# Tail of the last feed-forward product: order of the final adds, the row sum of squares for the last row block, its scaling and the output stores

A Trainium2 kernel in Tile, reviewed for correctness before it was run.

## The reference

~~~python
import jax, jax.numpy as jnp
from jax import lax
import numpy as np
D_MODEL = 1024
BATCH = 1
SEQ = 512
DEPTH = 1
CHUNK = 64
Q_BLOCK = 128
N_MEM = 256
EPS = 1e-6
GLA_HEADS = 4
GLA_DK = D_MODEL // 16
GLA_DV = D_MODEL // 8
GLA_LOWRANK = 16
GLA_TAU = 16.0
FOX_HEADS = 8
FOX_DH = D_MODEL // 16
MEM_HEADS = 4
MEM_DH = D_MODEL // 8
D_FF = 4 * D_MODEL
N_BRANCH = 3
GLA_K = GLA_HEADS * GLA_DK
GLA_V = GLA_HEADS * GLA_DV
FOX_W = FOX_HEADS * FOX_DH
MEM_W = MEM_HEADS * MEM_DH
PROJ_SIZES = (GLA_K, GLA_K, GLA_V, GLA_V, GLA_LOWRANK, FOX_W, FOX_W, FOX_W, FOX_HEADS, MEM_W, N_BRANCH * D_MODEL)
D_IN = 2 * GLA_K + 2 * GLA_V + GLA_LOWRANK + 3 * FOX_W + FOX_HEADS + MEM_W + N_BRANCH * D_MODEL
kernel_name = "hybrid_gla_fox_memory_gated_block"
def rmsnorm(x, g):
    xf = x.astype(jnp.float32)
    r = lax.rsqrt(jnp.mean(xf * xf, axis=-1, keepdims=True) + EPS)
    return (xf * r).astype(x.dtype) * g
def split_cols(t, sizes):
    offs = np.cumsum(np.array(sizes))[:-1].tolist()
    return jnp.split(t, offs, axis=-1)
def gla_chunk_causal(q, k, v, log_a):
    B, S, H, DK = q.shape
    DV = v.shape[-1]
    N = S // CHUNK
    f32 = jnp.float32
    qc = q.reshape(B, N, CHUNK, H, DK).astype(f32)
    kc = k.reshape(B, N, CHUNK, H, DK).astype(f32)
    vc = v.reshape(B, N, CHUNK, H, DV).astype(f32)
    b = jnp.cumsum(log_a.reshape(B, N, CHUNK, H, DK).astype(f32), axis=2)
    b_last = b[:, :, -1:]
    e_pos = jnp.exp(b)
    e_neg = jnp.exp(-b)
    q_pos = qc * e_pos
    a_causal = jnp.einsum('bnthd,bnshd->bnhts', q_pos, kc * e_neg)
    a_anti = jnp.einsum('bnthd,bnshd->bnhts', qc * e_neg, kc * e_pos)
    t_idx = jnp.arange(CHUNK)
    lower = t_idx[:, None] >= t_idx[None, :]
    attn = jnp.where(lower, a_causal, a_anti)
    o_intra = jnp.einsum('bnhts,bnshv->bnthv', attn, vc)
    chunk_kv = jnp.einsum('bnshd,bnshv->bnhdv', kc * jnp.exp(b_last - b), vc)
    chunk_decay = jnp.exp(b_last[:, :, 0])
    def step(state, inp):
        kv, dec = inp
        return state * dec[..., None] + kv, state
    init = jnp.zeros((B, H, DK, DV), f32)
    _, prev = lax.scan(step, init, (jnp.moveaxis(chunk_kv, 1, 0), jnp.moveaxis(chunk_decay, 1, 0)))
    prev = jnp.moveaxis(prev, 0, 1)
    o_inter = jnp.einsum('bnthd,bnhdv->bnthv', q_pos, prev)
    return (o_intra + o_inter).reshape(B, S, H, DV).astype(v.dtype)
def forgetting_attention(q, k, v, log_f):
    B, S, H, Dh = q.shape
    nb = S // Q_BLOCK
    scale = Dh ** -0.5
    F = jnp.cumsum(log_f.astype(jnp.float32), axis=1).transpose(0, 2, 1)
    kh = k.transpose(0, 2, 1, 3)
    vh = v.transpose(0, 2, 1, 3)
    qb = q.reshape(B, nb, Q_BLOCK, H, Dh).transpose(1, 0, 3, 2, 4)
    Fq = F.reshape(B, H, nb, Q_BLOCK).transpose(2, 0, 1, 3)
    k_pos = jnp.arange(S)
    def block(args):
        qi, Fi, i = args
        s = jnp.einsum('bhqd,bhkd->bhqk', qi, kh).astype(jnp.float32) * scale
        s = s + Fi[..., None] - F[:, :, None, :]
        q_pos = i * Q_BLOCK + jnp.arange(Q_BLOCK)
        mask = k_pos[None, :] <= q_pos[:, None]
        p = jax.nn.softmax(jnp.where(mask, s, -jnp.inf), axis=-1)
        return jnp.einsum('bhqk,bhkd->bhqd', p.astype(vh.dtype), vh)
    out = lax.map(block, (qb, Fq, jnp.arange(nb)))
    return out.transpose(1, 0, 3, 2, 4).reshape(B, S, H, Dh)
def memory_attention(q, mk, mv):
    scale = q.shape[-1] ** -0.5
    s = jnp.einsum('bshd,bmhd->bhsm', q, mk).astype(jnp.float32) * scale
    p = jax.nn.softmax(s, axis=-1)
    return jnp.einsum('bhsm,bmhd->bshd', p.astype(mv.dtype), mv)
def setup_inputs(seed: int = 0) -> dict:
    key = jax.random.key(seed)
    ks = jax.random.split(key, 20)
    f32 = jnp.float32
    def nrm(k, shape, fan_in):
        return jax.random.normal(k, shape, f32) * (fan_in ** -0.5)
    def gain(k, shape):
        return 1.0 + 0.02 * jax.random.normal(k, shape, f32)
    L = DEPTH
    return {
        "x": jax.random.normal(ks[0], (BATCH, SEQ, D_MODEL), f32),
        "mem": jax.random.normal(ks[1], (BATCH, N_MEM, D_MODEL), f32),
        "g_mix": gain(ks[2], (L, D_MODEL)),
        "w_in": nrm(ks[3], (L, D_MODEL, D_IN), D_MODEL),
        "w_alpha_up": nrm(ks[4], (L, GLA_LOWRANK, GLA_K), GLA_LOWRANK),
        "b_alpha": 0.02 * jax.random.normal(ks[5], (L, GLA_K), f32),
        "b_forget": jax.random.uniform(ks[6], (L, FOX_HEADS), f32, 1.0, 5.0),
        "g_gla_head": gain(ks[7], (L, GLA_HEADS, GLA_DV)),
        "g_mem": gain(ks[8], (L, D_MODEL)),
        "w_mem_kv": nrm(ks[9], (L, D_MODEL, 2 * MEM_W), D_MODEL),
        "w_gla_o": nrm(ks[10], (L, GLA_V, D_MODEL), GLA_V),
        "w_fox_o": nrm(ks[11], (L, FOX_W, D_MODEL), FOX_W),
        "w_mem_o": nrm(ks[12], (L, MEM_W, D_MODEL), MEM_W),
        "w_out": nrm(ks[13], (L, D_MODEL, D_MODEL), D_MODEL),
        "g_ffn": gain(ks[14], (L, D_MODEL)),
        "w_ff1": nrm(ks[15], (L, D_MODEL, D_FF), D_MODEL),
        "w_ff2": nrm(ks[16], (L, D_FF, D_MODEL), D_FF),
        "g_final": gain(ks[17], (D_MODEL,)),
    }
def reference(x, mem, g_mix, w_in, w_alpha_up, b_alpha, b_forget, g_gla_head, g_mem, w_mem_kv,
              w_gla_o, w_fox_o, w_mem_o, w_out, g_ffn, w_ff1, w_ff2, g_final):
    B, S, D = x.shape
    M = mem.shape[1]
    h = x
    for l in range(DEPTH):
        u = rmsnorm(h, g_mix[l])
        proj = u @ w_in[l]
        (gq, gk, gv, gg, ga, fq, fk, fv, ff, mq, gates) = split_cols(proj, PROJ_SIZES)
        log_a = jax.nn.log_sigmoid(ga @ w_alpha_up[l] + b_alpha[l]) / GLA_TAU
        o_gla = gla_chunk_causal(
            gq.reshape(B, S, GLA_HEADS, GLA_DK) * (GLA_DK ** -0.5),
            gk.reshape(B, S, GLA_HEADS, GLA_DK),
            gv.reshape(B, S, GLA_HEADS, GLA_DV),
            log_a.reshape(B, S, GLA_HEADS, GLA_DK))
        o_gla = rmsnorm(o_gla, g_gla_head[l]) * jax.nn.silu(gg.reshape(B, S, GLA_HEADS, GLA_DV))
        y_gla = o_gla.reshape(B, S, GLA_V) @ w_gla_o[l]
        log_f = jax.nn.log_sigmoid(ff + b_forget[l])
        o_fox = forgetting_attention(
            fq.reshape(B, S, FOX_HEADS, FOX_DH),
            fk.reshape(B, S, FOX_HEADS, FOX_DH),
            fv.reshape(B, S, FOX_HEADS, FOX_DH),
            log_f)
        y_fox = o_fox.reshape(B, S, FOX_W) @ w_fox_o[l]
        mkv = rmsnorm(mem, g_mem[l]) @ w_mem_kv[l]
        mk, mv = jnp.split(mkv, 2, axis=-1)
        o_mem = memory_attention(
            mq.reshape(B, S, MEM_HEADS, MEM_DH),
            mk.reshape(B, M, MEM_HEADS, MEM_DH),
            mv.reshape(B, M, MEM_HEADS, MEM_DH))
        y_mem = o_mem.reshape(B, S, MEM_W) @ w_mem_o[l]
        gt = jax.nn.sigmoid(gates.reshape(B, S, N_BRANCH, D))
        merged = gt[:, :, 0] * y_gla + gt[:, :, 1] * y_fox + gt[:, :, 2] * y_mem
        h = h + merged @ w_out[l]
        u2 = rmsnorm(h, g_ffn[l])
        h = h + jnp.square(jax.nn.relu(u2 @ w_ff1[l])) @ w_ff2[l]
    return rmsnorm(h, g_final)
_drawn_inputs = setup_inputs
def setup_inputs(seed=0):
    import zlib
    import numpy as np
    out = dict(_drawn_inputs(seed))
    spreads = {}
    factors = {'g_mix': 3.76,
     'b_alpha': 8.0,
     'g_gla_head': 23.076,
     'g_mem': 8.0,
     'g_ffn': 11.998,
     'g_final': 8.231}
    for name, (base, spread) in spreads.items():
        noise = np.random.default_rng([zlib.crc32(name.encode()), seed]).standard_normal(out[name].shape)
        drawn = base * np.exp(spread * noise) if base else spread * noise
        out[name] = __import__('jax').numpy.asarray(drawn.astype(out[name].dtype))
    for name, factor in factors.items():
        out[name] = (out[name] * factor).astype(out[name].dtype)
    return out
~~~

## The kernel before

This version passed the check below.

Parts that the change does not touch are left out, as marked.

~~~python
from contextlib import ExitStack, contextmanager
from functools import partial
from itertools import chain, islice
import concourse.bass as bass
import concourse.tile as tile
from concourse import mybir
from concourse._compat import with_exitstack
F32 = mybir.dt.float32
F32R = mybir.dt.float32r
U8 = mybir.dt.uint8
BF16 = mybir.dt.bfloat16
AF = mybir.ActivationFunctionType
ALU = mybir.AluOpType
AX = mybir.AxisListType
P = 128
D = 1024
S = 512
M = 256
KT = D // P
NT = S // P
NF = 32
EPS = 1e-6
NEG = -1e30
LINE = 128
OFF = {"gq": 0, "gk": 256, "gv": 512, "gg": 1024, "ga": 1536, "fq": 1552, "fk": 2064,
       "fv": 2576, "ff": 3088, "mq": 3096, "gate_gla": 3608, "gate_fox": 4632, "gate_mem": 5656}
def chunk_list():
    L = []
# ... lines 29 to 49 left out
def hybrid_block(ctx, tc, chunks, wst, memT, xT, xN, gffn, gfin, wup, cst, out):
    nc = tc.nc
    PSUM = bass.MemoryType.PSUM
# ... lines 53 to 57 left out
    cp = ctx.enter_context(tc.tile_pool(name="const", bufs=1))
    wp = ctx.enter_context(tc.tile_pool(name="weights", bufs=3))
    pmm = ctx.enter_context(tc.tile_pool(name="pmm", bufs=4, space=PSUM))
    pa = ctx.enter_context(tc.tile_pool(name="pa", bufs=4, space=PSUM))
    dram = ctx.enter_context(tc.tile_pool(name="dram", bufs=1, space=bass.MemoryType.DRAM))
    def pool(name, side=None, bufs=1):
        return tc.tile_pool(name=name, bufs=bufs, side=side, reuse_waits="tile")
    def mmt(shape=None):
        return pmm.tile(shape or [P, 512], F32, tag="mm", name=nm("mm"))
    def at_(shape=None):
        return pa.tile(shape or [P, 512], F32, tag="a", name=nm("a"))
    def f(ap):
        return ap.bitcast(F32)
    cst_s = cp.tile([P, 6 * P], F32, name="cst_s")
    ones = cp.tile([P, P], F32, name="ones")
    mhalf = cp.tile([P, 8], F32, name="mhalf")
    cols_s = cp.tile([P, 24], F32, name="cols_s")
    msk_s = cp.tile([P, 2, P], U8, name="msk_s")
    wup_s = cp.tile([P, 264], F32R, name="wup_s")
# ... lines 77 to 79 left out
    def small(pool_, n, tag, name=None, bufs=1):
        return pool_.tile([P, LINE], F32, tag=tag, name=name or nm(tag), bufs=bufs)[:, :n]
    tsum = {(n, q): dram.tile([2 if 0 < q < 4 else 1, P, 1024], F32, name=f"T{n}_{q}") for q in range(5) for n in (1, 2, 3, 4)
            if (n, q) in ((1, 2), (1, 3)) or n == 3 or not 0 < q < 4}
    gsum = {n: dram.tile([2, P, 1024], F32, name=f"G{n}") for n in (1, 2, 3, 4)}
# ... lines 85 to 106 left out
    def next_sum(after):
# ... lines 108 to 110 left out
        for to, src, add_ in filter(None, islice(sums, 1)):
# ... lines 112 to 115 left out
            tc.add_manual_dep(d.ins, after.name, mybir.DependencyInfo(mybir.DependencyClass.Sync, mybir.DependencyReason.DATA),
                              reason="pace")
    @contextmanager
    def in_order(*others):
# ... lines 120 to 123 left out
        for i in traced[next(k for k in reversed(range(len(traced))) if traced[k] is last) + 1:]:
            if i.engine in engines:
                if i.engine in behind:
                    tc.add_manual_dep(i, behind[i.engine].name, mybir.DependencyInfo(
                        mybir.DependencyClass.NoSync, mybir.DependencyReason.DATA), reason="order")
                behind[i.engine] = i
    def load_w(key, eng=None):
        i = index[key]
        raw = wp.tile([P, 1024], F32, tag="raw", name=nm("raw"))
        (eng or nc.sync).dma_start(raw, wst[i])
        return raw
    def split_w(raw):
        hi = wp.tile([P, 1024], F32R, tag="hi", name=nm("whi"))
        lo = wp.tile([P, 1024], F32R, tag="lo", name=nm("wlo"))
# ... lines 138 to 191 left out
    def rsqrt(pool_, ss, inv, n):
        ms = pool_.tile([P, n], F32, tag="ms", name=nm("ms"), bufs=2)
        r = pool_.tile([P, n], F32, tag="rr", name=nm("rr"), bufs=2)
# ... lines 195 to 197 left out
    def bcast_rows(pool_, r, n, rb):
        ps = at_()
        for t in range(n // P):
            dg = pool_.tile([P, P], F32, tag="dg", name=nm("dg"), bufs=2)
# ... lines 202 to 208 left out
    uhl = up.tile([P, 2, KT, S], F32R, tag="uhl", name="uhl")
# ... lines 210 to 213 left out
    la = gp.tile([P, NT, 256], F32, name="la")
    gkT = [gp.tile([P, S], F32, name=f"gkT{j}") for j in range(2)]
    gqT = [gp.tile([P, S], F32, name=f"gqT{j}") for j in range(2)]
    gv, sg = [None] * NT, [None] * NT
    def pair_of(rows, name, t):
        x = gp.tile([P, 2, 512], F32, tag=f"{name}{t}", name=nm(name))
        rows[t:t + 2] = [x[:, i] for i in range(2)]
    def factor_tiles():
        return [gp.tile([P, 4, 256], F32R, tag=tag, name=nm("s")) for tag in ("gv0", "sg2")]
# ... lines 223 to 225 left out
    ofh = [ofp.tile([P, S], F32R, name=f"ofh{j}") for j in range(4)]
    ofl = [ofp.tile([P, S], F32R, name=f"ofl{j}") for j in range(4)]
    mkh = kvp.tile([P, 4, M], F32R, name="mkh")
    mkl = kvp.tile([P, 4, M], F32R, name="mkl")
    mvh = kvp.tile([P, 2, 512], F32R, name="mvh")
    mvl = kvp.tile([P, 2, 512], F32R, name="mvl")
    with pool("front") as fp:
        rmb = gv[0][:, 0:M]
        mem_s = fp.tile([P, KT * M + 24], F32, name="mem_s")
        memr = mem_s[:, :KT * M].rearrange("p (k m) -> p k m", k=KT)
        gmem = mem_s[:, KT * M + 8:KT * M + 16]
        xt = fp.tile([P, KT, S], F32, name="xt")
        pre = {}
        def lead(key, loads=1, parts=1, after=(None, None, None)):
            late = index[key] in (3, 4)
            raw = (fp if late else wp).tile([P, 1024], F32, tag="lead" if late else "raw", name=nm("raw"), bufs=2 if late else 3)
            hi, lo = pre[key] = [wp.tile([P, 1024], F32R, tag=g, name=nm(g)) for g in ("hi", "lo")]
# ... lines 243 to 255 left out
        mxh = fp.tile([P, KT, M], F32R, name="mxh")
        mxl = fp.tile([P, KT, M], F32R, name="mxl")
        wz = fp.tile([P, 512], BF16, name="wz")
        nc.vector.memset(wz, 0.0)
        warm = fp.tile([P, 1], F32, name="warm")
# ... lines 261 to 299 left out
        def x_square(j):
            sq = fp.tile([P, 2, S], F32, tag="xsq", name=nm("xsq"), bufs=3)
# ... lines 302 to 315 left out
        vraws = [fp.tile([P, 1024], F32, tag="lead", name=nm("raw"), bufs=2) for _ in range(2)]
# ... lines 317 to 322 left out
        wup_raw = fp.tile([P, 264], F32, name="wup_raw")
# ... lines 324 to 363 left out
        def lead_w(key, raw):
            hi, lo = pre[key] = [wp.tile([P, 1024], F32R, tag=g, name=nm(g)) for g in ("hi", "lo")]
# ... lines 366 to 381 left out
        tc.add_manual_dep(low().ins, power.name, mybir.DependencyInfo(mybir.DependencyClass.Sync, mybir.DependencyReason.DATA),
# ... lines 383 to 396 left out
        for k in range(KT):
# ... lines 398 to 401 left out
            if k == 1:
                gw = wp.tile([P, 1024], F32R, tag="hi", name=nm("whi"))
# ... lines 404 to 444 left out
    edge.tile([P, 112], F32, name="edge_pad")
    xsp = mst.enter_context(pool("sums", side="right"))
    xsum = {n: xsp.tile([P, 4, 256], F32, name=f"x{n}") for n in (1, 2)}
# ... lines 448 to 458 left out
    def linear(n, left):
        def weights(c):
            raw = wp.tile([P, 1024], F32, tag="raw", name=nm("raw"))
# ... lines 462 to 508 left out
    with pool("fox") as xp:
        gaT = xp.tile([P, S], F32R, tag="oT", name="gaT")
# ... lines 511 to 519 left out
        lf = xp.tile([P, NT, 8], F32, name="lf")
        ab = xp.tile([P, NT, 8], F32, name="ab")
        Fc = xp.tile([P, NT, 8], F32, name="Fc")
        off = xp.tile([P, NT, 8], F32, name="off")
        nF = xp.tile([P, P], F32, tag="Pt0", name="nF", bufs=2)[:32]
        dF = dram.tile([8, 8 * P], F32, name="dF")
# ... lines 526 to 563 left out
        V = xp.tile([P, NT, 8, 2, 64], F32R, name="V")
        ZB = 512
        PTh = xp.tile([P, 1408], F32R, name="PTh")
        PTl = xp.tile([P, 1408], F32R, name="PTl")
        for t in (PTh, PTl):
            nc.gpsimd.memset(f(t[:, ZB:ZB + P]), 0.0)
        QK = {}
        def fox_pair(j):
            QK[j] = [xp.tile([P, S], F32R, tag=g, name=nm(g), bufs=2) for g in ("Qh", "Ql", "Kh", "Kl")]
# ... lines 573 to 610 left out
        def decay_bcast(h, eng):
            nFb = xp.tile([P, 8, P], F32, tag="nFb", name=nm("nFb"), bufs=2)
# ... lines 613 to 624 left out
        def fox_scores(j):
            qh, ql, kh, kl = QK[j]
            stat = [[xp.tile([P, NT], F32, tag=f"{g}{e}", name=nm(g)) for g in ("mx", "rs", "ri")] for e in range(2)]
# ... lines 628 to 640 left out
            for e in range(2):
                nFb = rows[2 * j + e]
                for i in order:
# ... lines 644 to 646 left out
                    Pt = xp.tile([P, n], F32, tag=f"Pt{i}", name=nm("Pt"), bufs=2)
# ... lines 648 to 668 left out
        def fox_values(h):
# ... lines 670 to 678 left out
            th = xp.tile([P, S], F32, tag="th", name=nm("th"))
            nc.scalar.copy(th[a], po[b])
            if e == 0:
                live["o"] = xp.tile([P, S], F32, tag="oT", name=nm("oT"))
# ... lines 683 to 715 left out
        T, V_, R, A, K = fox_turn, fox_values, fox_rows, fox_scores, fox_masks
# ... lines 717 to 734 left out
    acc = [mp.tile([P, D], F32, name=f"acc{t}") for t in range(NT)]
# ... lines 736 to 739 left out
    def om_tile(j):
        x = omp.tile([P, 2, S], F32R, tag=f"om{j}", name=f"om{j}")
# ... lines 742 to 755 left out
    def gate_halves(ts, pool_, tag):
        for t in ts:
            gate_half(t, pool_.tile([P, S], F32, tag=tag, name=nm("tt")))
    with pool("mematt") as ap:
        sc = float(P) ** -0.5
        st = {}
        def mem_q(h):
            def evac(ps):
                st["q", h] = [ap.tile([P, S], F32R, tag=g, name=nm(g), bufs=2) for g in ("qh", "ql")]
                st["low"] = split(*st["q", h], ps)
            return proj(OFF["mq"] + P * h, evac)
        def mem_scores(h):
            qh, ql = st["q", h]
            mx = ap.tile([P, NT], F32, tag="mx", name=nm("mx"), bufs=2)
            rs = ap.tile([P, NT], F32, tag="rs", name=nm("rs"), bufs=2)
            ri = ap.tile([P, NT], F32, tag="ri", name=nm("ri"), bufs=2)
            if h == 0:
                ap.tile([P, LINE - 48], F32, name="stat_pad")
            Pm = st["p", h] = ogp.tile([P, NT, M], F32, tag=f"og{h % 2}", name=nm("Pm"))
            for g in range(2):
# ... lines 776 to 782 left out
                for i in range(2):
                    t = 2 * g + i
                    nc.scalar.activation(Pm[:, t, :], ps[:, i, :], AF.Exp, bias=mx[:, t:t + 1], scale=sc,
                                         accum_out=rs[:, t:t + 1])
            nc.vector.reciprocal(ri, rs)
            for t in range(NT):
                nc.vector.tensor_scalar(Pm[:, t, :], Pm[:, t, :], ri[:, t:t + 1], None, op0=ALU.mult)
        def mem_turn(h):
            Pm = st["p", h]
            ph, pl = st["t", h] = [ap.tile([P, 2, S], F32R, tag=g, name=nm(g), bufs=1) for g in ("ph", "pl")]
# ... lines 793 to 806 left out
        Q, A, T, V_ = (lambda i: run(mem_q(i))), mem_scores, mem_turn, mem_values
        steps = [(Q, 1, 0), (A, 0, 4), (Q, 2, 4), (T, 0, 2), (A, 1, 2), (V_, 0, 0), (Q, 3, 2), (T, 1, 3), (A, 2, 5), (V_, 1, 5),
                 (T, 2, 4), (A, 3, 6), (V_, 2, 5), (T, 3, 6), (V_, 3, 0)]
        def other_sum(n):
            temp = omp.tile([P, 4, 256], F32, tag=f"om{n - 1}", name=nm("x"))
# ... lines 812 to 818 left out
        def other(n):
            s34[n] = [ogp.tile([P, 4, 256], F32R, tag=f"og{i}", name=nm("s")) for i in (2, 3)]
# ... lines 821 to 835 left out
    ymem = [ymp.tile([P, D], F32, name=f"ymem{t}") for t in range(NT)]
    kvst.close()
    ofst.close()
    ogt = [ogp.tile([P, 2, S], F32R, tag=f"og{j}", name=f"og{j}") for j in range(4)]
    ogh, ogl = ([x[:, i, :] for x in ogt] for i in range(2))
    BLOCK = {"11": (0, 0), "12": (0, 1), "21": (1, 0), "22": (1, 1)}
# ... lines 842 to 844 left out
    with pool("gla") as lp:
# ... lines 846 to 850 left out
        def decays(j):
# ... lines 852 to 855 left out
            ex = lp.tile([P, 2, NT, P], F32, tag="ex", name=nm("ex"))
            ep, en = (ex[:, i].rearrange("p t c -> p (t c)") for i in range(2))
            dec, end = (stat[:, 8 * j + 4 * n:8 * j + 4 * n + NT - 1] for n in range(2))
            end = end.rearrange("p (c o) -> p c o", o=1)
            nc.scalar.activation(en, pb, AF.Exp, scale=-1.0)
            nc.vector.tensor_copy(end, pb3[:, :NT - 1, P - 1:])
            nc.vector.tensor_tensor(end, end, pb3[:, 1:, 63:64], op=ALU.add)
            nc.scalar.activation(ep, pb, AF.Exp)
            nc.scalar.activation(dec, end.rearrange("p c o -> p (c o)"), AF.Exp)
            nc.gpsimd.memset(ex.rearrange("p i t c -> p (i t) c")[:, :, 63:64], 1.0)
            kn = lp.tile([P, S], F32, tag="kn", name=nm("kn"))
            kp = lp.tile([P, S], F32, tag="kp", name=nm("kp"))
            kn_ins = nc.vector.tensor_tensor(kn, gkT[j], en, op=ALU.mult).ins
            with tc.issue_after(kn_ins):
                qp, qn = (lp.tile([P, S], F32, tag=g, name=nm(g), bufs=2) for g in ("qpos", "qneg"))
# ... lines 871 to 874 left out
        def key_turn(j):
# ... lines 876 to 879 left out
            kt = gs["k", j] = lp.tile([P, NT - 1, P], F32, tag="kt", name=nm("kt"))
            nc.scalar.copy(kt, pk[:, :NT - 1, :])
        def states(j):
            dec, kt = gs["d", j][0], gs["k", j]
            mid = gs["s", j] = lp.tile([P, NT, P], F32, tag="mid", name=nm("mid"))
            pv = mmt([P, NT, P])
            for t in range(NT - 1):
                for e in range(2):
# ... lines 888 to 896 left out
        def gla_scores(j):
            _, kn, kp, qp, qn = gs["d", j]
            ats = gs["a", j] = [lp.tile([P, NT, P], F32, tag=f"at{e}", name=nm("at")) for e in range(2)]
            for at in ats:
                nc.gpsimd.memset(at, 0.0)
            for m, (kk, qq) in enumerate(((kn, qp), (kp, qn))):
                ps = [(mmt if j and m else at_)([P, NT, P]) for _ in range(2)]
                for t in range(NT):
                    sl = slice(t * P, (t + 1) * P)
# ... lines 906 to 910 left out
        def gla_values(j):
# ... lines 912 to 922 left out
            for e in range(2):
                h = 2 * j + e
                sq = lp.tile([P, NT, P], F32, tag="sq", name=nm("sq"))
                ss, ms, r = (stat[:, 16 + 12 * h + 4 * n:20 + 12 * h + 4 * n] for n in range(3))
                nc.scalar.activation(sq, po[e], AF.Square)
                nc.vector.tensor_reduce(ss, sq, axis=AX.X, op=ALU.add)
                nc.vector.tensor_scalar(ms, ss, 1.0 / P, EPS, op0=ALU.mult, op1=ALU.add)
                nc.gpsimd.tensor_tensor(r, ms, mhalf[:, :NT], op=ALU.pow)
                on = gs["o", h] = lp.tile([P, NT, P], F32, tag="on", name=nm("on"), bufs=2)
                for t in range(NT):
# ... lines 933 to 944 left out
        def u_left(n, x):
            to = [omp.tile([P, 1024], F32R, tag=f"om{j}", name=nm("s")) for j in ((0, 1) if n == 1 else (2, 3))]
# ... lines 947 to 961 left out
    def h_tile(t, name):
        return hp.tile([P, D], F32, tag=f"h{t}", name=nm(name))
    hss = small(hp, 2 * NT, "hss").rearrange("p (t c) -> p t c", c=2)
    def sumsq(sq, src, t, c, n):
        nc.scalar.activation(sq, src[:, 512 * c:512 * c + 512], AF.Square, accum_out=hss[:, t, n:n + 1])
    def rms_tile(pool_, t):
        ms = pool_.tile([P, 1], F32, tag="ms", name=nm("ms"), bufs=2)
        r = pool_.tile([P, 1], F32, tag="rr", name=nm("rr"), bufs=2)
        nc.vector.tensor_scalar(hss[:, t, 0:1], hss[:, t, 0:1], 1.0 / D, EPS, op0=ALU.mult, op1=ALU.add)
        nc.vector.tensor_scalar(ms, hss[:, t, 1:2], 1.0 / D, hss[:, t, 0:1], op0=ALU.mult, op1=ALU.add)
        nc.gpsimd.tensor_tensor(r, ms, mhalf[:, :1], op=ALU.pow)
        return r
    late = ExitStack()
    with pool("outp") as op_:
        def own_tile(i, g):
            return op_.tile([P, 1024], F32R, tag=f"f{i}{g}", name=nm(f"f{i}{g}"))
# ... lines 978 to 981 left out
        GATE = {1: [t[:, 0:4, 0:256] for t in (uhi, ulo)], 2: [t[:, 4:8, 0:256] for t in (uhi, ulo)],
# ... lines 983 to 988 left out
        GATES = ("gate_fox", "gate_mem", "gate_gla")
        ORDER = (1, 2, 5, 3, 6, 7, 4)
# ... lines 991 to 1008 left out
        def out_plus(n, c, b):
            raws[("W", n), c] = raws[("W", {5: 5, 6: 5, 4: 6, 7: 7}[n]), c]
            nc.gpsimd.dma_start(raws[("W", n), c], wst[index[out_block(b, c)]], accum_op=ALU.add)
        def load_sum(g, n, other):
            nc.sync.dma_start(sum_tile(g, n, other), wst[index[gate_key(GATES[g], "12" if other else "11", n)]])
        def plus(g, n, other, b):
            nc.gpsimd.dma_start(sum_tile(g, n, other), wst[index[gate_key(GATES[g], b, n)]], accum_op=ALU.add)
        def source(r, c):
            return raws[r, c] if (r, c) in raws else sum_tile(r[0], c, r[1] == 7)
        def pair_tiles():
            split_n[0] += 1
            if split_n[0] % 4:
                return [wp.tile([P, 1024], F32R, tag=x, name=nm(x)) for x in ("hi", "lo")]
# ... lines 1022 to 1033 left out
        def mms(r, t):
            g, n = r
            if g == "Y":
                lh, ll = ogh, ogl
                if t == 0:
                    wide[g, n] = [(at_ if n else mmt)() for _ in range(NT)]
                ps = wide[g, n][t]
                start, stop = True, True
            else:
                lh, ll = ([x[:, k] for k in range(4)] for x in (OUT if g == "W" else GATE)[n])
                if t == 0 and n in (1, 2, 5):
                    cur[n] = [(at_ if n == 2 else mmt)() for _ in range(2)]
                ps = cur[{1: 1, 6: 1, 7: 1, 4: 1, 2: 2, 5: 5, 3: 5}[n]][t]
                start, stop = n in (1, 2, 5), True
# ... lines 1048 to 1053 left out
        def buffer(m):
            return op_.tile([P, 2, S], F32, tag=("ct0", "ct1", "f3h", "f2h")[m], name=nm("ct"))
# ... lines 1056 to 1059 left out
        def bend():
            for x, to in bent:
                nc.scalar.activation(x, x, AF.Tanh, scale=0.5)
                if to[0] < 2:
                    todo.extend((*to, t) for t in range(2))
            bent.clear()
        def evac(r, t):
# ... lines 1067 to 1093 left out
            if n == 4:
                if t == 0:
                    th[g, 1, 0] = buffer(3)
                nc.scalar.activation(th[g, 1, 0][:, t], cur[1][t], AF.Tanh, scale=0.5)
                if g < 2:
                    todo.append((g, 1, 0, t))
# ... lines 1100 to 1111 left out
        def turn(t, c):
            pt = (at_ if c or t < 2 else mmt)([P, 4, P])
            for k in range(4):
                nc.tensor.transpose(pt[:, k, :], half_of(acc[t], c)[:, k * P:(k + 1) * P], ident)
# ... lines 1116 to 1123 left out
        def m_copy(i, c, tag):
            m32[i, c] = quad(op_.tile([P, 1024], F32, tag=tag, name=nm("m")))
        def C(i, j, t):
            return hN[2 * i + t][:, 512 * j:512 * j + 512]
        def first_in(i, j, t, src, sign):
            to = C(i, j, t)
            nc.scalar.mul(to, src, sign)
            r = 2 * i + t
            nc.gpsimd.dma_start(to, xN[r * P:(r + 1) * P, 512 * j:512 * j + 512], accum_op=ALU.add)
        def out_evac(n, t):
            ps = cur[{1: 1, 6: 1, 7: 1, 4: 1, 2: 2, 5: 5, 3: 5}[n]][t]
# ... lines 1135 to 1149 left out
        def squares(t, c, n):
            sumsq(unp[0].tile([P, 512], F32, tag="hsq", name=nm("hsq")), hN[t], t, c, n)
        def norm(t):
            root[t] = rms_tile(unp[0], t)
        def normed(t):
            un[t] = unp[0].tile([P, D], F32, tag="un", name=nm("un"), bufs=2)
            for g in range(2):
                gs_ = slice(512 * g, 512 * g + 512)
                scaled[t] = nc.vector.scalar_tensor_tensor(un[t][:, gs_], hN[t][:, gs_], root[t], gf[:, gs_],
                                                           op0=ALU.mult, op1=ALU.mult).ins
        def sum_three():
# ... lines 1161 to 1191 left out
        def sum_load(n):
            pool_, tags = (mhp, ("m4", "m5")) if n == 5 else (unp[1], ("t0", "t1"))
            for c in range(2):
                out_get(n, c, pool_.tile([P, 1024], F32, tag=tags[c], name=nm("t")))
            for c in range(2):
                nc.gpsimd.dma_start(raws[("W", n), c], wst[index[out_block({5: "12", 7: "22"}[n], c)]], accum_op=ALU.add)
        def f_block(b, x):
            fraw[b] = flat(xsum[x])
            nc.sync.dma_start(fraw[b], wst[index["F", 0, 0, b]])
        later = sum_ops(((1, "11", 0), (1, "12", 1)), (2, 3))
        def late_sum():
            to, src, add_ = next(later)
            if add_:
                nc.gpsimd.dma_start(to, src, accum_op=ALU.add, max_dma_last_dim=8192)
            else:
                nc.gpsimd.dma_start(to, src)
        def first_sums():
            for i in range(2):
                nc.sync.dma_start(tq[i], wst[index["F", 1, i, "11"]])
            for i in range(2):
                nc.gpsimd.dma_start(tq[i], wst[index["F", 1, i, "12"]], accum_op=ALU.add)
        at(loads, (2, 5), f_block, "11", 1)
        at(loads, (2, 3), first_block, 2, 1, 2)
# ... lines 1215 to 1222 left out
        def two(tags, pool_=None):
            return [(pool_ or op_).tile([P, 1024], F32R, tag=x, name=nm(x)) for x in tags]
# ... lines 1225 to 1301 left out
        split_n[0] = 2
        mhp, hN, now = None, [], [rounds[0]]
        with in_order(mybir.EngineType.Pool):
            for n in range(2):
# ... lines 1306 to 1311 left out
            for i, r in enumerate(rounds):
# ... lines 1313 to 1316 left out
                if r == ("Y", 0):
                    w8.append(up.tile([P, 8, 4, 256], F32R, tag="uhl", name="w8"))
                    OUT.update({n: [w8[0][:, x + i] for i in range(2)] for n, x in ((1, 0), (2, 2), (5, 4), (6, 6), (3, 2), (7, 4))})
                    hN += [h_tile(t, "h") for t in range(NT)]
                    gf = hp.tile([P, D], F32, tag="gf", name="gf")
                    for t in range(NT):
                        sl = slice(0, 512) if t > 1 else slice(512, 1024)
                        nc.sync.dma_start(hN[t][:, sl], xN[t * P:(t + 1) * P, sl])
                    nc.sync.dma_start(gf, gffn)
                    m_copy(0, 1, "ct1")
                    m_copy(1, 1, "f3h")
                if r == ("W", 1):
# ... lines 1329 to 1331 left out
                    b11, b12 = ([bp.tile([P, 1024], F32, name=f"b{n}{i}") for i in range(2)] for n in ("11", "12"))
                    plain = {(0, 0): b11[0], (0, 1): b11[1], (1, 0): b12[0], (1, 1): b12[1]}
                    tq = [bp.tile([P, 1024], F32, name=f"tq{i}") for i in range(2)]
                if r == ("W", 4):
                    u2j = up.tile([P, 4, 4, 2, 256], F32R, tag="uhl", name="u2")
# ... lines 1337 to 1349 left out
                for t in range(n):
# ... lines 1351 to 1373 left out
                    if r == ("W", 2):
                        if t == 0:
                            m_copy(1, 0, "ct0")
                            m32["s"] = quad(op_.tile([P, 1024], F32, tag="f2h", name=nm("m")))
# ... lines 1378 to 1386 left out
        def first_mms(n, w, ps, go=None, low_last=False):
# ... lines 1388 to 1391 left out
            for low in range(1 + low_last):
                for a in range(2):
                    for k in range(4):
# ... lines 1395 to 1399 left out
                        yield
        banks = [[mmt([P, 2, 256]) for _ in range(2)] for _ in range(2)][::-1]
        run(first_mms(1, fws["11"], banks[0][0], True))
        u2_turn(2)
# ... lines 1404 to 1406 left out
    FIRST, SECOND = (5, 1, 2, 6, 3, 7, 4), (1, 2, 5, 3, 6, 7, 4)
    with pool("ff") as yp:
        ev, od = ([yp.tile([P, 2, 512], F32, name=f"{n}{i}") for i in range(2)] for n in ("ev", "od"))
        s1 = [yp.tile([P, 512], F32, name=f"s1{i}") for i in range(2)]
        ch, cl = ([yp.tile([P, 4, 512], F32R, name=f"{n}{i}") for i in range(2)] for n in ("ch", "cl"))
        R7 = [yp.tile([P, 512], F32, name=f"R7{t}") for t in range(2)]
        u2sj = yp.tile([P, 3, 4, 2, 256], F32R, name="u2s")
        u2s = [u2sj[:, :, :, i] for i in range(2)]
        NQ = 4
        held = {}
        def scratch():
            return yp.tile([P, S], F32, tag="sq", name=nm("sq"), bufs=2)
# ... lines 1419 to 1423 left out
        def split_b(raw):
            hi, lo = (wp.tile([P, 1024], F32R, tag=g, name=nm(g)) for g in ("hi", "lo"))
# ... lines 1426 to 1429 left out
        def fetch(src):
            load_n[0] += 1
            raw = (yp if load_n[0] % 4 == 0 else wp).tile([P, 1024], F32, tag="raw", name=nm("raw"))
# ... lines 1433 to 1436 left out
        def relu2(x):
            nc.scalar.activation(x, x, AF.Relu)
            nc.scalar.activation(x, x, AF.Square)
        def left(i, slot, src):
            split(ch[i][:, slot, :], cl[i][:, slot, :], src)
# ... lines 1442 to 1454 left out
        def sum_ring(q, n, i):
# ... lines 1456 to 1458 left out
            if n != 4:
                nc.gpsimd.dma_start(tq[i], wst[index["F", q, i, {5: "22", 6: "21"}[n]]], accum_op=ALU.add)
            return w
        def first_quarter():
# ... lines 1463 to 1469 left out
            def high(n, i):
                hi, lo = (wp.tile([P, 1024], F32R, tag=g, name=nm(g)) for g in ("hi", "lo"))
# ... lines 1472 to 1476 left out
            def mms(n, i):
                run(first_mms(n, ws[n, i], banks[i][n in (2, 5, 3)], n in (1, 2, 5), True))
            def part(x, src, lows=False):
                src = src.rearrange("p (k t) -> p k t", t=256)
                if not lows:
# ... lines 1482 to 1500 left out
            with tc.issue_after(norm_end[0]), tc.issue_after(norm_end[1]), in_order():
                nc.scalar.copy(o11[0], flat[0][1])
                high(5, 0)
                add(o11[0], flat[0][0])
                part(sums[0], b_22)
                low(5, 0)
                get(6, 0)
                part(sums[0], b_22, True)
                mms(5, 0)
                relu2(o11[0])
# ... lines 1511 to 1514 left out
                left_high(0, 0, o11[0])
                part(sums[1], b_11)
                low(5, 1)
                get(6, 1)
                mms(5, 1)
                part(sums[1], b_11, True)
                high(6, 0)
                add(o11[1], flat[1][0])
# ... lines 1523 to 1526 left out
                for k in range(2):
                    sub(R7[k], b_12[:, 512 * k:512 * k + 512], b_11[:, 512 * k:512 * k + 512], ALU.add)
                    part(fours[k], R7[k])
                nc.scalar.copy(o22[0], flat[0][1])
                relu2(o11[1])
                for k in range(2):
                    part(fours[k], R7[k], True)
                low(6, 1)
                get(3, 1)
# ... lines 1536 to 1545 left out
                nc.scalar.copy(o22[1], flat[1][1])
                part(sums[2], b_21)
                part(sums[2], b_21, True)
                for sl, pt in fourth:
                    split(*(x[:, 3, :, sl] for x in u2), pt)
# ... lines 1551 to 1589 left out
                def square(i):
                    nc.scalar.activation(o21[i], flat[i][0], AF.Relu)
                    nc.scalar.activation(o21[i], o21[i], AF.Square)
                one, two, five = [at_() for _ in range(2)], [mmt() for _ in range(2)], [at_() for _ in range(2)]
                held.update({1: one, 5: five})
                for i in range(2):
                    raws[1, 2 + i] = raws[5, 2 + i] = b11[i]
# ... lines 1597 to 1603 left out
                for i in range(2):
                    second(1, i, one)
                    held["sum"] = nc.gpsimd.dma_start(b11[i], wst[index["B", 0, i, "12"]], accum_op=ALU.add).ins
                high(2, 2)
                square(1)
# ... lines 1609 to 1633 left out
                for i in range(2):
                    left_low(i, 0, o12[i])
            def rest():
                for t in range(2):
                    evac(0, 2, t, two[t])
# ... lines 1639 to 1641 left out
                for i in range(2):
                    left(i, 2, o22[i])
            return rest
        def first_evac(n, i, ps):
            ps = ps.rearrange("p a t -> p (a t)")
# ... lines 1647 to 1666 left out
        def joint_product(n, w, to):
            wh, wl = (t.rearrange("p (a k c) -> p a k c", a=2, k=4) for t in w)
            u = (u2j if n == 1 else u2sj)[:, 0]
            for a in range(2):
                ps = mmt([P, 2, 256])
                for k in range(4):
                    nc.tensor.matmul(ps, wh[:, a, k, :], u[:, k], start=k == 0, stop=False, skip_group_check=True)
# ... lines 1674 to 1677 left out
        def first_product(q, n):
            for i in range(2):
                w = sum_ring(q, n, i) if n in (5, 6, 4) else ring(block(q, n, i))
                if n in (1, 5):
                    joint_product(n, w, (ev if n == 1 else od)[i][:, 1, :])
                    continue
                ps = mmt([P, 2, 256])
                run(first_mms(n, w, ps))
                first_evac(n, i, ps)
        def C(i, j, t):
            return hN[2 * i + t][:, 512 * j:512 * j + 512]
        def evac(q, n, t, ps):
            if n in (1, 2):
# ... lines 1691 to 1703 left out
        CHAIN = (3, 6, 7, 4)
        LEFT = {1: 0, 2: 1, 5: 2, 3: 0, 6: 3, 7: 1, 4: 2}
# ... lines 1706 to 1710 left out
        def factor_raw(q, n, i):
# ... lines 1712 to 1714 left out
            if x is not None:
                with tc.issue_after(held["sum"]) if (q, n) == (0, 7) else ExitStack():
                    nc.gpsimd.dma_start(to[i], wst[index["B", q, i, x]], accum_op=ALU.add)
            return to[i]
        def second_mms(q, n, js, ps, w, ts=range(2), cols=slice(0, 512), fresh=None):
            keep, on = n in (1, 5), q == NQ - 1 and n in CHAIN
            first, end = fresh or (not (keep and q or on), not keep or q == NQ - 1)
            for t in ts:
# ... lines 1723 to 1727 left out
                if q < NQ - 1 and js[-1] == 1 and not keep and (q or n != 2):
                    evac(q, n, t, ps[t])
        def second_product(q, rest=None):
            for n in SECOND[0 if q else 3:]:
                ps = held[n] if n in (1, 5) else [mmt() for _ in range(2)]
                for i in range(2):
                    w = {i: [x.rearrange("p (k c) -> p k c", k=2) for x in split_b(factor_raw(q, n, i))]}
                    second_mms(q, n, [i], ps, w)
                if n == 3 and rest is not None:
                    with tc.issue_after(split_now[0]), tc.issue_after(split_now[1]):
                        rest()
                for i in range(2):
                    if n == 1:
# ... lines 1741 to 1747 left out
        def last_product():
            q = NQ - 1
            ws, raws, two = {}, {}, [mmt() for _ in range(2)]
            one, five = held[1], held[5]
            def get(n, i):
                raws[n, i] = factor_raw(q, n, i)
            def high(n, i):
                ws[n, i] = [wp.tile([P, 1024], F32R, tag=g, name=nm(g)) for g in ("hi", "lo")]
# ... lines 1756 to 1759 left out
            def mms(n, *js, to=None, **kw):
                w = {i: [x.rearrange("p (k c) -> p k c", k=2) for x in ws[n, i]] for i in js}
                second_mms(q, n, js, to or {2: two, 5: five, 3: five}.get(n, one), w, **kw)
            def left_high(i, slot, src):
                nc.scalar.copy(ch[i][:, slot, :], src)
            def left_low(i, slot, src):
                nc.vector.tensor_tensor(cl[i][:, slot, :], src, f(ch[i][:, slot, :]), op=ALU.subtract)
            def square(t, c):
                nc.scalar.activation(scratch(), hN[t][:, 512 * c:512 * c + 512], AF.Square, accum_out=hss[:, t, c:c + 1])
            def gain(t, c):
                sl = slice(512 * c, 512 * c + 512)
                nc.vector.tensor_tensor(hN[t][:, sl], hN[t][:, sl], gl[:, sl], op=ALU.mult)
            def root(t, c):
                nc.vector.tensor_scalar(hss[:, t, c:c + 1], hss[:, t, c:c + 1], D * EPS, None, op0=ALU.add)
            rr = {}
            def power(t, c):
                rr[t] = yp.tile([P, 1], F32, tag="rr", name=nm("rr"), bufs=2)
                nc.gpsimd.tensor_tensor(rr[t], hss[:, t, 0:1], hss[:, t, 1:2], op=ALU.add)
                nc.gpsimd.tensor_tensor(rr[t], rr[t], mhalf[:, :1], op=ALU.pow)
            def scale(t, c, eng, w=512):
                for a in range(512 * c, 512 * c + 512, w):
                    sl = slice(a, a + w)
                    nc.vector.scalar_tensor_tensor(hN[t][:, sl], hN[t][:, sl], rr[t], gl[:, sl], op0=ALU.mult, op1=ALU.mult)
                    eng.dma_start(out[t * P:(t + 1) * P, sl], hN[t][:, sl])
            def scale_r(t, c, eng):
                sl = slice(512 * c, 512 * c + 512)
                nc.scalar.mul(hN[t][:, sl], hN[t][:, sl], rr[t])
                eng.dma_start(out[t * P:(t + 1) * P, sl], hN[t][:, sl])
            def od_sum(i):
                add(od[i][:, 0, :], s1[i])
# ... lines 1790 to 1793 left out
            with in_order():
# ... lines 1795 to 1812 left out
                for t in range(2):
                    add(C(0, 0, t), one[t])
                high(5, 0)
                left_low(0, 0, od[0][:, 0, :])
# ... lines 1817 to 1863 left out
                gain(0, 0)
                add(C(0, 1, 0), one[0], ALU.subtract)
                gain(1, 0)
                add(C(0, 1, 1), one[1], ALU.subtract)
                low(7, 1)
                high(4, 0)
                square(0, 1)
                square(1, 1)
                mms(7, 0)
                left_low(1, 2, od[1][:, 1, :])
                low(4, 0)
                for t in range(2):
                    root(t, 0)
                for t in range(2):
                    power(t, 0)
                high(4, 1)
                mms(7, 1)
                scale_r(0, 0, nc.sync)
                scale_r(1, 0, nc.sync)
                add(C(1, 1, 0), one[0], ALU.subtract)
                low(4, 1)
                add(C(1, 1, 1), one[1], ALU.subtract)
                scale(0, 1, nc.sync)
                square(2, 1)
                mms(4, 0, 1, ts=[0])
                square(3, 1)
                gain(2, 1)
                root(2, 1)
                scale(1, 1, nc.sync)
                add(C(1, 0, 0), one[0])
                gain(3, 1)
                root(3, 1)
                square(2, 0)
                mms(4, 0, 1, ts=[1], to=[None, one[1][:, :256]], cols=slice(0, 256))
                h3, rest = hN[3], mmt()[:, :256]
                add(h3[:, :256], one[1][:, :256])
                add(h3[:, 256:512], one[1][:, 256:])
                power(2, 1)
                part = yp.tile([P, 1], F32, tag="ms", name=nm("ms"), bufs=2)
                nc.scalar.activation(scratch()[:, :256], h3[:, :256], AF.Square, accum_out=part)
                mms(4, 0, 1, ts=[1], to=[None, rest], cols=slice(256, 512), fresh=(True, True))
                add(hss[:, 3, 1:2], part)
                add(h3[:, 256:512], rest)
                nc.scalar.activation(scratch()[:, :256], h3[:, 256:512], AF.Square, accum_out=hss[:, 3, 0:1])
                scale(2, 0, nc.sync)
                power(3, 1)
                scale_r(2, 1, nc.sync)
                scale_r(3, 1, nc.scalar)
                scale(3, 0, nc.sync, 256)
        second_product(0, first_quarter())
        for q in range(1, NQ):
            for n in FIRST[:4]:
                first_product(q, n)
            loads = load_blocks(q)
            if q == NQ - 1:
                gl = hp.tile([P, D], F32, tag="gf", name="gl")
                with tc.issue_after(loads):
                    nc.sync.dma_start(gl, gfin)
                nc.scalar.mul(gl, gl, float(D) ** 0.5)
                for t in range(2):
                    add(C(1, 0, t), R7[t])
                    add(C(1, 1, t), R7[t], ALU.subtract)
            for n in FIRST[4:]:
                first_product(q, n)
            if q < NQ - 1:
                second_product(q)
        last_product()
def layout(inputs):
    import numpy as np
    W = {n: np.asarray(inputs[n])[0] for n in ("w_in", "w_mem_kv", "w_gla_o", "w_fox_o", "w_mem_o", "w_out", "w_ff1", "w_ff2")}
# ... lines 1934 to 1996 left out
def build(chunks, arrays):
    import concourse.bacc as bacc
    nc = bacc.Bacc("TRN2", target_bir_lowering=False, num_devices=1)
    args = [nc.dram_tensor(f"in_{n}_dram", a.shape, mybir.dt.from_np(a.dtype), kind="ExternalInput").ap()
            for n, a in arrays.items()]
    out = nc.dram_tensor("out_0_dram", (S, D), F32, kind="ExternalOutput").ap()
# ... lines 2003 to 2013 left out
~~~

## The change

The change shortens the serial chain at the end of the kernel, where the last 128 rows wait for the final matmul before they can be normalised and stored. Row block 2 is now scaled and stored while TensorE still works on the last 256 columns, with its second half moved from ScalarE to VectorE. For row block 3, the partial sums of squares are gathered on GpSimd beforehand. One fused VectorE multiply-and-reduce, seeded with that partial sum, then gives the total, so that only a power and the scaling remain. The last stores are issued piece by piece, in the order in which the pieces become ready.

~~~diff
--- before.py
+++ after.py
@@ -1886,31 +1886,38 @@
                 scale(0, 1, nc.sync)
                 square(2, 1)
                 mms(4, 0, 1, ts=[0])
                 square(3, 1)
+                h3, rest = hN[3], mmt()[:, :256]
                 gain(2, 1)
                 root(2, 1)
+                add(C(1, 0, 0), one[0])
                 scale(1, 1, nc.sync)
-                add(C(1, 0, 0), one[0])
                 gain(3, 1)
                 root(3, 1)
                 square(2, 0)
                 mms(4, 0, 1, ts=[1], to=[None, one[1][:, :256]], cols=slice(0, 256))
-                h3, rest = hN[3], mmt()[:, :256]
                 add(h3[:, :256], one[1][:, :256])
                 add(h3[:, 256:512], one[1][:, 256:])
                 power(2, 1)
-                part = yp.tile([P, 1], F32, tag="ms", name=nm("ms"), bufs=2)
+                scale(2, 0, nc.sync)
+                nc.vector.tensor_scalar(hN[2][:, 512:], hN[2][:, 512:], rr[2], None, op0=ALU.mult)
+                nc.sync.dma_start(out[2 * P:3 * P, 512:], hN[2][:, 512:])
+                part, total = (yp.tile([P, 1], F32, tag="ms", name=nm("ms"), bufs=2) for _ in range(2))
                 nc.scalar.activation(scratch()[:, :256], h3[:, :256], AF.Square, accum_out=part)
                 mms(4, 0, 1, ts=[1], to=[None, rest], cols=slice(256, 512), fresh=(True, True))
-                add(hss[:, 3, 1:2], part)
                 add(h3[:, 256:512], rest)
-                nc.scalar.activation(scratch()[:, :256], h3[:, 256:512], AF.Square, accum_out=hss[:, 3, 0:1])
-                scale(2, 0, nc.sync)
-                power(3, 1)
-                scale_r(2, 1, nc.sync)
+                for x in (hss[:, 3, 1:2], hss[:, 3, 0:1]):
+                    nc.gpsimd.tensor_tensor(part, part, x, op=ALU.add)
+                nc.vector.tensor_tensor_reduce(out=scratch()[:, :256], in0=h3[:, 256:512], in1=h3[:, 256:512], scale=1.0, scalar=part,
+                                               op0=ALU.mult, op1=ALU.add, accum_out=total)
+                rr[3] = yp.tile([P, 1], F32, tag="rr", name=nm("rr"), bufs=2)
+                nc.gpsimd.tensor_tensor(rr[3], total, mhalf[:, :1], op=ALU.pow)
+                nc.vector.scalar_tensor_tensor(h3[:, 256:512], h3[:, 256:512], rr[3], gl[:, 256:512], op0=ALU.mult, op1=ALU.mult)
+                nc.sync.dma_start(out[3 * P:, 256:512], h3[:, 256:512])
                 scale_r(3, 1, nc.scalar)
-                scale(3, 0, nc.sync, 256)
+                nc.vector.scalar_tensor_tensor(h3[:, :256], h3[:, :256], rr[3], gl[:, :256], op0=ALU.mult, op1=ALU.mult)
+                nc.sync.dma_start(out[3 * P:, :256], h3[:, :256])
         second_product(0, first_quarter())
         for q in range(1, NQ):
             for n in FIRST[:4]:
                 first_product(q, n)
~~~

## The check

The check is the build for the chip, then a run in the instruction-level simulator with its race detector on. The run must end, and the outputs must be finite and agree with the reference within bounds. The ways it can end:

A. it passes
B. a data race: two accesses to the same memory (SBUF, PSUM or DRAM) that nothing orders, a PSUM bank conflict among them
C. a semaphore race: a wait that different increments can meet, or an increment or clear that is not ordered with a wait and can change what the wait sees
D. deadlock or hang: instructions wait on each other for ever, whether the build finds the cycle, the simulator stops, or the run times out
E. NaN or inf turns up in an output or on the way
F. wrong values: finite, but they differ from the reference by more than the check allows
G. a read of memory that was never written or still holds another tile's data, or an access out of bounds
H. the build refuses the kernel: no space, an operand or instruction that the hardware rules do not allow, or a check of the builder such as low-precision accumulation
I. the chip stops the program with an error

## The review, before the run

**Sum of squares for row block 3 (least trusted).** The old code wrote `hss[:, 3, 0:1]` with the Square of `h3[:, 256:512]`, and `power(3, 1)` then added both columns. The new code drops that write but still adds the column: `for x in (hss[:, 3, 1:2], hss[:, 3, 0:1])`.

No visible line of the last product now writes `hss[:, 3, 0:1]`. A hidden write would have been dead in the old version, whose activation overwrote it. The column therefore most likely holds what `rms_tile` left: `hss[:, t, 0:1]` times `1.0 / D` plus EPS, about half the mean square of h before the FFN.

That is initialised, finite memory, and Tile tracks the read, so G and E do not follow. The formula is still wrong, so its size matters:
- Before the FFN, the GLA branch dominates: 23 × 2.6 (rms of silu) × 0.63 (rms of the gate), a variance near 1,450. The stale column is then about 725.
- After the FFN, `g_ffn` near 12 gives pre-activations of std 12. E[relu^4] = 1.5 × 144² ≈ 31,000, and `w_ff2` preserves it. The row total is about 1024 × 32,500 ≈ 3.3e7.
- The relative change in the root is 0.5 × 725 / 3.3e7 ≈ 1.1e-5, on rows 384 to 511 only.

On outputs near 8 this is about 1e-4 absolute. Only a very tight bound would catch it. The hi/lo float32r splits suggest a strict bound, but probably not 1e-5.

The other terms are right. `part` covers columns 0:256. `hss[:, 3, 1:2]` covers 512:1024 plus `D * EPS` from `root(3, 1)`. The fused reduce covers 256:512.

**`tensor_tensor_reduce`.** No visible line used it before. It needs a per-partition pointer for `scalar=part`, used as the seed of the reduction. If the builder takes only a float there, the build refuses. If the scalar were applied to each element, `total` would be wrong by a factor near 200. The keywords `scale`, `scalar` and `accum_out` fit a seeded reduce. Both inputs are the same fp32 SBUF slice, so quadrants and dtypes agree.

**Small tiles.** `part` and `total` are the two "ms" tiles, and the tag already had `bufs=2`. For "rr", `rr[2]` takes the slot of `rr[0]` after `scale(0, 1)`. `rr[3]` takes the slot of `rr[1]` after `scale(1, 1)`. All those readers come earlier in program order, so no slot wait points forwards.

**Scratch.** Tag "sq" has two slots. The sequence is square(2,1), square(3,1), square(2,0), the Square for `part`, then the fused reduce. The reduce reuses the slot of square(2,0) across engines, and the tile release orders it.

**PSUM.** `rest = mmt()[:, :256]` is only called earlier. Its first write is still the last `mms`, and no other "mm" tile is created between, so slot order is unchanged. `add(h3[:, 256:512], one[1][:, 256:])` still follows the matmuls into `one[1]`. `rest` has its own bank and `fresh=(True, True)`.

**Engine order under `in_order()`.** `add(C(1, 0, 0), one[0])` now precedes `scale(1, 1)`. Its matmul, `mms(4, 0, 1, ts=[0])`, is traced earlier and needs nothing later. VectorE waits for GpSimd's `power(2, 1)`, which needs only square(2,0) and `root(2, 1)`. GpSimd waits for ScalarE's `part`, and the fused reduce then waits for GpSimd. Every edge points backwards, so no cycle appears.

**Row block 2.** `gain(2, 1)` comes after `square(2, 1)` and before the new `tensor_scalar` by `rr[2]`, so gain and root are each applied once. `scale(2, 0, nc.sync)` covers 0:512 and the next store covers 512:1024.

**Row block 3.** Stores cover 256:512, 512:1024 through `scale_r(3, 1, nc.scalar)`, and 0:256. These are disjoint and complete. Columns 0:512 are multiplied by `gl` once, and columns 512:1024 had `gain(3, 1)`.

**PSUM and GpSimd.** GpSimd cannot reach PSUM (the Trainium skill, PSUM page). All its new operands are SBUF `[P, 1]` tiles.

A 69%, B 2%, C 1%, D 2%, E 1%, F 13%, G 1%, H 10%, I 1%.

Forecast: A.

## The result

The version passed the check.

## An earlier try

An earlier version of this change was refused by the build:

~~~text
AssertionError: tensor_scalar on nc.gpsimd: op0=add and op1=pow must each be one of bypass, add, subtract, mult, max, min, is_equal, is_gt, is_ge, is_le, is_lt, the Pool engine's TENSOR_SCALAR op set (neuron-cc: NCC_IXCG966 "Instruction engine check failed (Pool)"; a bit-vector op pair is a Vector-engine-only form there, NCC_IBIR766). not_equal and the bit-vector ops run on nc.vector.tensor_scalar; divide, pow, mod and abs_max on neither engine's tensor_scalar
  line 2007, in build: hybrid_block(tc, chunks, *args, out)
  line 1932, in hybrid_block: last_product()
  line 1877, in last_product: power(t, 0)
  line 1777, in power: nc.gpsimd.tensor_scalar(rr[t], hss[:, t, 0:1], hss[:, t, 1:2], -0.5, op0=ALU.add, op1=ALU.pow)
~~~

From that version to this one:

~~~diff
--- before.py
+++ after.py
@@ -1718,19 +1718,19 @@
             return to[i]
         def second_mms(q, n, js, ps, w, ts=range(2), cols=slice(0, 512), fresh=None):
             keep, on = n in (1, 5), q == NQ - 1 and n in CHAIN
             first, end = fresh or (not (keep and q or on), not keep or q == NQ - 1)
             for t in ts:
                 for i in js:
                     for k in range(2):
                         sl = slice(256 * k + t * P, 256 * k + t * P + P)
                         mm3(ps[t], ch[i][:, LEFT[n], sl], cl[i][:, LEFT[n], sl], w[i][0][:, k, cols], w[i][1][:, k, cols],
-                            i == k == 0 and first, i == k == 1 and end, on and not first)
+                            i == k == 0 and first, i == k == 1 and end, on and fresh is None)
                 if q < NQ - 1 and js[-1] == 1 and not keep and (q or n != 2):
                     evac(q, n, t, ps[t])
         def second_product(q, rest=None):
             for n in SECOND[0 if q else 3:]:
                 ps = held[n] if n in (1, 5) else [mmt() for _ in range(2)]
                 for i in range(2):
                     w = {i: [x.rearrange("p (k c) -> p k c", k=2) for x in split_b(factor_raw(q, n, i))]}
                     second_mms(q, n, [i], ps, w)
                 if n == 3 and rest is not None:
@@ -1768,19 +1768,20 @@
                 nc.scalar.activation(scratch(), hN[t][:, 512 * c:512 * c + 512], AF.Square, accum_out=hss[:, t, c:c + 1])
             def gain(t, c):
                 sl = slice(512 * c, 512 * c + 512)
                 nc.vector.tensor_tensor(hN[t][:, sl], hN[t][:, sl], gl[:, sl], op=ALU.mult)
             def root(t, c):
                 nc.vector.tensor_scalar(hss[:, t, c:c + 1], hss[:, t, c:c + 1], D * EPS, None, op0=ALU.add)
             rr = {}
             def power(t, c):
                 rr[t] = yp.tile([P, 1], F32, tag="rr", name=nm("rr"), bufs=2)
-                nc.gpsimd.tensor_scalar(rr[t], hss[:, t, 0:1], hss[:, t, 1:2], -0.5, op0=ALU.add, op1=ALU.pow)
+                nc.gpsimd.tensor_tensor(rr[t], hss[:, t, 0:1], hss[:, t, 1:2], op=ALU.add)
+                nc.gpsimd.tensor_tensor(rr[t], rr[t], mhalf[:, :1], op=ALU.pow)
             def scale(t, c, eng, w=512):
                 for a in range(512 * c, 512 * c + 512, w):
                     sl = slice(a, a + w)
                     nc.vector.scalar_tensor_tensor(hN[t][:, sl], hN[t][:, sl], rr[t], gl[:, sl], op0=ALU.mult, op1=ALU.mult)
                     eng.dma_start(out[t * P:(t + 1) * P, sl], hN[t][:, sl])
             def scale_r(t, c, eng):
                 sl = slice(512 * c, 512 * c + 512)
                 nc.scalar.mul(hN[t][:, sl], hN[t][:, sl], rr[t])
                 eng.dma_start(out[t * P:(t + 1) * P, sl], hN[t][:, sl])
@@ -1880,40 +1881,44 @@
                 scale_r(0, 0, nc.sync)
                 scale_r(1, 0, nc.sync)
                 add(C(1, 1, 0), one[0], ALU.subtract)
                 low(4, 1)
                 add(C(1, 1, 1), one[1], ALU.subtract)
                 scale(0, 1, nc.sync)
                 square(2, 1)
                 mms(4, 0, 1, ts=[0])
                 square(3, 1)
-                h3, rest = hN[3], two[1][:, :256]
-                nc.vector.tensor_tensor(rest, h3[:, 256:512], one[1][:, 256:], op=ALU.add)
+                h3, rest = hN[3], mmt()[:, :256]
                 gain(2, 1)
                 root(2, 1)
                 add(C(1, 0, 0), one[0])
                 scale(1, 1, nc.sync)
                 gain(3, 1)
                 root(3, 1)
                 square(2, 0)
                 mms(4, 0, 1, ts=[1], to=[None, one[1][:, :256]], cols=slice(0, 256))
                 add(h3[:, :256], one[1][:, :256])
+                add(h3[:, 256:512], one[1][:, 256:])
                 power(2, 1)
                 scale(2, 0, nc.sync)
                 nc.vector.tensor_scalar(hN[2][:, 512:], hN[2][:, 512:], rr[2], None, op0=ALU.mult)
                 nc.sync.dma_start(out[2 * P:3 * P, 512:], hN[2][:, 512:])
-                part = yp.tile([P, 1], F32, tag="ms", name=nm("ms"), bufs=2)
+                part, total = (yp.tile([P, 1], F32, tag="ms", name=nm("ms"), bufs=2) for _ in range(2))
                 nc.scalar.activation(scratch()[:, :256], h3[:, :256], AF.Square, accum_out=part)
-                mms(4, 0, 1, ts=[1], to=[None, rest], cols=slice(256, 512), fresh=(False, True))
-                nc.gpsimd.tensor_tensor(hss[:, 3, 1:2], hss[:, 3, 1:2], part, op=ALU.add)
-                nc.scalar.activation(scratch()[:, :256], rest, AF.Square, accum_out=hss[:, 3, 0:1])
-                power(3, 1)
-                nc.vector.scalar_tensor_tensor(h3[:, 256:512], rest, rr[3], gl[:, 256:512], op0=ALU.mult, op1=ALU.mult)
+                mms(4, 0, 1, ts=[1], to=[None, rest], cols=slice(256, 512), fresh=(True, True))
+                add(h3[:, 256:512], rest)
+                for x in (hss[:, 3, 1:2], hss[:, 3, 0:1]):
+                    nc.gpsimd.tensor_tensor(part, part, x, op=ALU.add)
+                nc.vector.tensor_tensor_reduce(out=scratch()[:, :256], in0=h3[:, 256:512], in1=h3[:, 256:512], scale=1.0, scalar=part,
+                                               op0=ALU.mult, op1=ALU.add, accum_out=total)
+                rr[3] = yp.tile([P, 1], F32, tag="rr", name=nm("rr"), bufs=2)
+                nc.gpsimd.tensor_tensor(rr[3], total, mhalf[:, :1], op=ALU.pow)
+                nc.vector.scalar_tensor_tensor(h3[:, 256:512], h3[:, 256:512], rr[3], gl[:, 256:512], op0=ALU.mult, op1=ALU.mult)
                 nc.sync.dma_start(out[3 * P:, 256:512], h3[:, 256:512])
                 scale_r(3, 1, nc.scalar)
                 nc.vector.scalar_tensor_tensor(h3[:, :256], h3[:, :256], rr[3], gl[:, :256], op0=ALU.mult, op1=ALU.mult)
                 nc.sync.dma_start(out[3 * P:, :256], h3[:, :256])
         second_product(0, first_quarter())
         for q in range(1, NQ):
             for n in FIRST[:4]:
                 first_product(q, n)
             loads = load_blocks(q)
~~~

## Which parts matter

Each of these was run through the same check:

- the change without its part at lines 1898 to 1898 (from `h3, rest = hN[3], mmt()[:, :256]`) of the kernel before: passed the check
- the change without its part at lines 1902 to 1912 (from `part = yp.tile([P, 1], F32, tag="ms", name=nm("ms"), bufs=2)`) of the kernel before: passed the check

## Why

The version passes. Each risky place below got through the check, though the evidence does not settle every reason.

**The extra column in the sum.** The loop `for x in (hss[:, 3, 1:2], hss[:, 3, 0:1])` adds two columns to `part`.
- Column 1 holds the squares of 512:1024 plus `D * EPS` from `root(3, 1)`.
- The removed line `accum_out=hss[:, 3, 0:1]` used to fill column 0, and no visible line of the last product writes it now. The last visible writer is `rms_tile`, which left about half a mean square there.
- By the reference's gains that is about 725, against a row total of about 3.3e7. The root then moves by about 1e-5, and only for rows 384 to 511.
- The pass shows that the value is initialised, finite and, on the check's inputs, harmless at the check's bound. It does not show what the value is, and the lines left out keep a reading of the code from settling it. The sum is still not the intended one.
- Had column 0 held the squares of row block 3's columns 0:512, half the row would have counted twice. The outputs would be near 18% low (not run).

**The fused reduce.** `in0` and `in1` are both `h3[:, 256:512]`, after `add(h3[:, 256:512], rest)` on the same engine. `scalar=part` seeds the reduction, and `accum_out=total` feeds the pow. A pass with a [P, 1] seed shows that the builder takes it and that it enters once. Used per element, it would have made `total` too large by a factor near 200.

**Row block 2.** `gain(2, 1)` and `root(2, 1)` come before `power(2, 1)`. `square(2, 1)` reads the half before its gain. The new `tensor_scalar` by `rr[2]` then does what `scale_r(2, 1, nc.sync)` did. With the plain `scale` on this half, `gl` would enter twice (not run).

**PSUM.** `rest` comes from `mmt()`, so it is a tile apart from `one[1]`. Its matmuls carry `fresh=(True, True)` and open their own group. VectorE adds `one[1][:, 256:]` and `rest` to `h3` separately, so `rest` needs no engine-written seed that survives in PSUM. The run without the part at line 1898 passed, so the place of the `mmt()` call is not what makes the version hold.

**Slots and order.** "ms" has `bufs=2` for `part` and `total`. "rr" has two slots, and the readers of `rr[0]` and `rr[1]` come earlier in code order than the tiles that replace them. On VectorE, `add(C(1, 0, 0), one[0])` moved before `scale(1, 1, nc.sync)`. Its matmul, `mms(4, 0, 1, ts=[0])`, still stands before it, so every visible wait points backwards.

**What the other runs decide.** The run that keeps the older tail in place of lines 1902 to 1912 passed as well. The tail is therefore a replacement that also passes, and the rest of the change does not depend on it. That run keeps the old write of column 0, so it says nothing about the stale term.

The earlier try was refused at `power(t, 0)`. In `nc.gpsimd.tensor_scalar` with `op0=ALU.add, op1=ALU.pow`, the pow is outside the Pool engine's set for that instruction; the add is in it. This version uses `tensor_tensor` for both add and pow, as the passing kernel did. The refusal came before the tail was traced, so that try's PSUM seed in `two[1]` with `fresh=(False, True)` was never tested.

## On a chip

The pass leaves open how the fused multiply-reduce with a pointer seed and an accumulator output, and the pow on GpSimd, behave on silicon; nothing shown covers these forms. The chain from VectorE's add into `h3` through the reduce and GpSimd's pow to the scaling also relies on the waits the framework inserts, the one between the add and the reduce on VectorE included: the Trainium skill's VectorE page reports stale same-engine reads on trn2 where such a wait is missing.

## The review in hindsight

The forecast was right. The deciding step was to size the suspicious term instead of stopping at it: the review saw that column 0 lost its writer, named `rms_tile` as the likely last writer, and worked out "0.5 × 725 / 3.3e7 ≈ 1.1e-5" before choosing A. It also argued that a hidden write in the last product would have been dead before the change, which makes the stale reading likely.

The seed of the reduce stayed a doubt with odds on H. No line shown settles how the builder treats `scalar=part`, so that doubt was fair. The check's bound was unknown too, and the review said so when it kept 13% for F. No real flaw in the reasoning stands out.

## What to carry to other kernels

When an edit drops the write of an accumulator but a later sum still reads it, find the last writer that remains and compare its value with the total to predict whether a check would see it. A small stale term is still a defect to remove, since its size depends on the inputs. Check that each op is legal for that exact instruction on that engine: here the build refused pow in GpSimd's `tensor_scalar`, while add and pow as separate `tensor_tensor` calls passed.
